# A change to a kernel

A Trainium2 kernel in Tile for eight cores. Each change is traced through the code before it is run; then its result is given, and at the end why.

## The inputs

From the reference program:

~~~python
D_MODEL = 1024
BATCH = 1
SEQ = 2048
DEPTH = 1
MIX_WIDTH = D_MODEL
GLA_HEADS = 4
GLA_DK = 64
GLA_DV = 128
GLA_QK = GLA_HEADS * GLA_DK
GLA_V = GLA_HEADS * GLA_DV
GLA_GATE_RANK = 16
GLA_GATE_NORM = 16.0
HGRN_HEADS = 4
HGRN_DF = 128
HGRN_DV = 128
HGRN_F = HGRN_HEADS * HGRN_DF
HGRN_V = HGRN_HEADS * HGRN_DV
D_FF = 4 * D_MODEL
CHUNK = 64
EPS = 1e-6
IN_SPLITS = (GLA_QK, GLA_QK, GLA_V, GLA_V, GLA_GATE_RANK, HGRN_F, HGRN_F, HGRN_V, HGRN_V)
IN_COLS = sum(IN_SPLITS)
kernel_name = "hybrid_gla_hgrn2_sandwich_block"
_drawn_inputs = setup_float32
def setup_float32(seed: int = 0) -> dict:
    key = jax.random.key(0)
    ks = jax.random.split(key, 16)
    f32 = jnp.float32
    def nrm(k, shape, fan_in):
        return jax.random.normal(k, shape, f32) * (fan_in ** -0.5)
    def gain(k, shape):
        return 1.0 + 0.02 * jax.random.normal(k, shape, f32)
    return {
        "x": jax.random.normal(ks[0], (BATCH, SEQ, D_MODEL), f32),
        "w_in": nrm(ks[1], (DEPTH, D_MODEL, IN_COLS), D_MODEL),
        "w_gk_up": nrm(ks[2], (DEPTH, GLA_GATE_RANK, GLA_QK), GLA_GATE_RANK),
        "b_gk": 0.02 * jax.random.normal(ks[3], (DEPTH, GLA_QK), f32),
        "gla_norm_w": gain(ks[4], (DEPTH, GLA_V)),
        "hgrn_norm_w": gain(ks[5], (DEPTH, HGRN_V)),
        "hgrn_lower_bounds": 0.01 * jax.random.normal(ks[6], (DEPTH + 1, HGRN_F), f32),
        "w_out": nrm(ks[7], (DEPTH, MIX_WIDTH, D_MODEL), MIX_WIDTH),
        "pre_mix_norm": gain(ks[8], (DEPTH, D_MODEL)),
        "post_mix_norm": gain(ks[9], (DEPTH, D_MODEL)),
        "pre_mlp_norm": gain(ks[10], (DEPTH, D_MODEL)),
        "post_mlp_norm": gain(ks[11], (DEPTH, D_MODEL)),
        "w_up": nrm(ks[12], (DEPTH, D_MODEL, D_FF), D_MODEL),
        "w_down": nrm(ks[13], (DEPTH, D_FF, D_MODEL), D_FF),
    }
def setup_float32(seed=0):
    import zlib
    import numpy as np
    out = dict(_drawn_inputs(seed))
    spreads = {}
    factors = {'b_gk': 8.0,
     'gla_norm_w': 74.749,
     'hgrn_norm_w': 70.787,
     'hgrn_lower_bounds': 56.634,
     'post_mix_norm': 10.173,
     'pre_mlp_norm': 41.018,
     'post_mlp_norm': 58.079}
    for name, (base, spread) in spreads.items():
        noise = np.random.default_rng([zlib.crc32(name.encode()), seed]).standard_normal(out[name].shape)
        drawn = base * np.exp(spread * noise) if base else spread * noise
        out[name] = __import__('jax').numpy.asarray(drawn.astype(out[name].dtype))
    for name, factor in factors.items():
        out[name] = (out[name] * factor).astype(out[name].dtype)
    return out
def setup_inputs():
    return {k: jnp.asarray(v).astype(jnp.bfloat16) for k, v in setup_float32(0).items()}
~~~

## The kernel

This version passes the check below. Parts that the changes do not touch are left out, as marked.

~~~python
import contextlib
import numpy as np
import concourse.bass as bass
from concourse import mybir
from concourse.replica_groups import get_cc_xor_peer_info
BF = mybir.dt.bfloat16
F32 = mybir.dt.float32
U16 = mybir.dt.uint16
AF = mybir.ActivationFunctionType
OP = mybir.AluOpType
EPS = 1e-6
GROUPS = [list(range(8))]
GMIN = -10.0
FMIN = float(np.exp(GMIN))
def input_shard_spec():
    return {"x": (None, ("core_a", "core_b", "hbm"), None)}
def kernel(tc, ins, outs):
    nc = tc.nc
    out = outs[0]
    w_in, w_out, w_up, w_dn = ins["w_in"][0], ins["w_out"][0], ins["w_up"][0], ins["w_down"][0]
    act, dve, pe, pool, sp = nc.scalar, nc.vector, nc.tensor, nc.gpsimd, nc.sync
    ENG = mybir.EngineType
# ... lines 23 to 34 left out
    with contextlib.ExitStack() as stack, tc.sbuf_pool(name="sb", bufs=1) as sb, tc.sbuf_pool(name="wp", bufs=8) as wp, \
            tc.sbuf_pool(name="tmp", bufs=2) as tp, tc.psum_pool(name="ps", bufs=4) as ps, \
            tc.manual_schedule(engines={ENG.PE, ENG.Activation, ENG.DVE, ENG.Pool, ENG.SP}):
        vra = sb.tile([8, 128], BF, name="vra")
        vrb = sb.tile([8, 128], BF, name="vrb")
        ident = sb.tile([128, 128], BF, name="ident")
        act.dma_start(out=ident[:], in_=ident_d[:, :])
        act.dma_start(out=vra[:], in_=ins["pre_mix_norm"][0].rearrange("(k p) -> k p", p=128))
        act.preload_act_table_set("natural_log_exp_and_others")
        exbl = sb.tile([128, 8, 12], BF, name="exbl")
        exall = sb.tile([128, 8, 768], BF, name="exall", tag="S1")
        cc = stack.enter_context(tc.collective(replica_groups=GROUPS, shared_outs=[exbl[:], exall[:]], sems=2))
        xt = [sb.tile([128, 1024], BF, name=f"xt{a}", tag=f"xt{a}") for a in range(2)]
        xv = ins["x"][0].rearrange("(a p) d -> a p d", p=128)
        sp.dma_start(out=xt[0][:], in_=xv[0])
        sp.dma_start(out=xt[1][:], in_=xv[1])
        pool.dma_start(out=vrb[:], in_=ins["hgrn_lower_bounds"].rearrange("l (k p) -> (l k) p", p=128))
        vr = sb.tile([18, 128], BF, name="vr")
        r0 = 0
        for nm, n in (("b_gk", 2), ("pre_mlp_norm", 8), ("gla_norm_w", 4), ("hgrn_norm_w", 4)):
            pool.dma_start(out=vr[r0:r0 + n, :], in_=ins[nm][0].rearrange("(k p) -> k p", p=128))
            r0 += n
        wtiles = {}
        def after(dma, dep):
            tc.add_manual_dep(dma.ins, dep.ins.name, mybir.DependencyInfo(mybir.DependencyClass.Sync, mybir.DependencyReason.DATA),
                              reason="keeps the DMA queues short ahead of an exchange")
        def wload(name, c0, n, splits=1, dep=None):
            t = wp.tile([128, 8, 512], BF, name="w", tag="w")
            st = n // splits
            for s in range(splits):
                d = sp.dma_start(out=t[:, :, s * st:(s + 1) * st],
                                 in_=w_in[:, c0 + s * st:c0 + (s + 1) * st].rearrange("(k p) c -> p k c", p=128))
                if dep is not None and s == 0:
                    after(d, dep)
            wtiles[name] = t
        wload("hf", 2064, 512, 2)
        wglr = sb.tile([128, 8, 16], BF, name="wglr")
        sp.dma_start(out=wglr[:], in_=w_in[:, 1536:1552].rearrange("(k p) c -> p k c", p=128))
        wgk = sb.tile([16, 256], BF, name="wgk")
        sp.dma_start(out=wgk[:], in_=ins["w_gk_up"][0])
        wload("qk", 0, 512)
        wload("gv", 512, 512)
        wload("hi", 2576, 512)
        pid = sp.partition_id()
        mrank = sb.tile([128, 8], F32, name="mrank")
        sp.dma_start(out=mrank[:], in_=rank_d[bass.ds(pid, 1)].rearrange("o p r -> (o p) r"))
        maskt = sb.tile([128, 128], U16, name="maskt")
        sp.dma_start(out=maskt[:], in_=mask_d[:, :])
        wload("hq", 1552, 512)
        wload("gg", 1024, 512)
        def load_more(dep):
            wo = []
            for i in range(2):
                t = wp.tile([128, 4, 1024], BF, name="w", tag="w")
                d = sp.dma_start(out=t[:], in_=w_out[i * 512:(i + 1) * 512, :].rearrange("(k p) c -> p k c", p=128))
                if i == 0:
                    after(d, dep)
                wo.append(t)
            pmx = sb.tile([128, 1024], BF, name="pmx")
            sp.dma_start(out=pmx[:], in_=ins["post_mix_norm"][0:1, :].to_broadcast([128, 1024]))
            pml = sb.tile([128, 1024], BF, name="pml")
            sp.dma_start(out=pml[:], in_=ins["post_mlp_norm"][0:1, :].to_broadcast([128, 1024]))
            xp1 = sb.tile([128, 1024], BF, name="xp1", tag="xt1")
            pmx1 = sb.tile([128, 512], BF, name="pmx1", tag="rB")
            pml1 = sb.tile([128, 512], BF, name="pml1", tag="zero")
            pair = sb.tile([128, 128], F32, name="pair", tag="rBh")
            sp.dma_start(out=pair[:], in_=pair_d[:, :])
            for h in range(2):
                rows, c = slice(h * 64, h * 64 + 64), slice(h * 512, h * 512 + 512)
                sp.dma_start(out=xp1[rows, :].rearrange("p (s c) -> p s c", s=2),
                             in_=ins["x"][0, 128:256, c].rearrange("(s t) c -> t s c", s=2))
                sp.dma_start(out=pmx1[rows, :], in_=ins["post_mix_norm"][0:1, c].to_broadcast([64, 512]))
                sp.dma_start(out=pml1[rows, :], in_=ins["post_mlp_norm"][0:1, c].to_broadcast([64, 512]))
            wu = []
            for i in range(8):
                t = wp.tile([128, 8, 512], BF, name="w", tag="w")
                sp.dma_start(out=t[:], in_=w_up[:, i * 512:(i + 1) * 512].rearrange("(k p) c -> p k c", p=128))
                wu.append(t)
            wd = []
            for i in range(8):
                t = wp.tile([128, 4, 1024], BF, name="w", tag="w")
                sp.dma_start(out=t[:], in_=w_dn[i * 512:(i + 1) * 512, :].rearrange("(k p) c -> p k c", p=128))
                wd.append(t)
            return wo, pmx, pml, wu, wd, xp1, pmx1, pml1, pair
        epsb = sb.tile([128, 1], F32, name="epsb")
        dve.memset(epsb[:], EPS)
        oneb = sb.tile([128, 1], F32, name="oneb")
        dve.memset(oneb[:], 1.0)
        ones = sb.tile([128, 128], BF, name="ones")
        dve.memset(ones[:], 1.0 / 128.0)
        zero = sb.tile([128, 256], F32, name="zero", tag="zero")
        dve.memset(zero[:], 0.0)
        warm = ps.tile([128, 256], F32, name="warm", tag="o", bufs=2)
        def warmup(n):
            for _ in range(n):
                pe.matmul(warm[:], lhsT=ones[:], rhs=zero[:].bitcast(BF)[:, 0:256], start=True, stop=True)
        warmup(11)
        sc_all = sb.tile([128, 3, 8, 128], BF, name="sc_all")
        for s in (0, 2):
            pool.memset(sc_all[:, s].bitcast(F32), 0.0)
        s0 = sb.tile([128, 8, 128], BF, name="s0")
        pool.memset(s0[:, 0:4, :].bitcast(F32), 0.0)
        ssx = sb.tile([128, 2, 2], F32, name="ssx")
        rx = sb.tile([128, 2], F32, name="rx")
        vT = sb.tile([128, 34], F32, name="vT")
        xrT = sb.tile([128, 8, 256], BF, name="xrT", tag="kdy")
        xnT = sb.tile([128, 8, 256], BF, name="xnT", tag="xnT")
        xps = {}
        def square_x(a):
            jk = tp.tile([128, 1024], BF, name="jk", tag="f2k", bufs=6)
            act.activation(jk[:, 0:512], xt[a][:, 0:512], AF.Square, accum_out=ssx[:, 0, a:a + 1])
            jk = tp.tile([128, 1024], BF, name="jk", tag="f2k", bufs=6)
            dve.scalar_tensor_tensor(out=jk[:, 512:], in0=xt[a][:, 512:], scalar=1.0, in1=xt[a][:, 512:], op0=OP.mult, op1=OP.mult,
                                     accum_out=ssx[:, 1, a:a + 1])
        def xevac_dve(a, k0, k1):
            dve.tensor_tensor(out=xrT[:, k0:k1, a * 128:(a + 1) * 128], in0=xps[a, k0 // 4][:, k0 % 4:k0 % 4 + k1 - k0],
                              in1=vT[:, k0:k1].unsqueeze(2).to_broadcast([128, k1 - k0, 128]), op=OP.mult)
        def xevac_act(a, k0, k1):
            for k in range(k0, k1):
                act.activation(xrT[:, k, a * 128:(a + 1) * 128], xps[a, k // 4][:, k % 4, :], AF.Copy, scale=vT[:, k:k + 1])
        vps = ps.tile([128, 8], BF, name="vps", tag="s", bufs=2)
        vpl = ps.tile([128, 8], BF, name="vpl", tag="s", bufs=2)
        for a in range(2):
            for hh in range(2):
                p = ps.tile([128, 4, 128], BF, name="xp", tag="z")
# ... lines 160 to 179 left out
        sm = sb.tile([128, 8, 4], F32, name="sm")
# ... lines 181 to 185 left out
        for a in range(2):
            dg = tp.tile([128, 128], BF, name="dg", tag="dg")
# ... lines 188 to 190 left out
        def zpair(wt, c0, xnT=xnT):
            p = ps.tile([128, 2, 256], F32, name="zp", tag="z")
            for j in range(2):
                for k in range(8):
                    pe.matmul(p[:, j, :], lhsT=wt[:, k, c0 + j * 128:c0 + (j + 1) * 128], rhs=xnT[:, k, :], start=(k == 0), stop=(k == 7))
            return p
        bT = sb.tile([128, 6, 256], F32, name="bT", tag="bT")
        kT = sb.tile([128, 6, 256], BF, name="kT")
        qT = sb.tile([128, 6, 256], BF, name="qT")
        gT = sb.tile([128, 6, 256], F32, name="gT", tag="xlt")
        sgf = []
        rB = sb.tile([128, 256], F32, name="rB", tag="rB")
        rBh = sb.tile([128, 256], BF, name="rBh", tag="rBh")
        for pr in range(2):
            p = zpair(wtiles["hf"], pr * 256, xrT)
            if pr == 0:
                rps = ps.tile([128, 256], F32, name="rps", tag="s", bufs=2)
                for a in range(2):
                    pe.matmul(rps[:, a * 128:(a + 1) * 128], lhsT=ones[:], rhs=dgx[a][:], start=True, stop=True)
                dve.tensor_scalar(out=rB[:], in0=rps[:], scalar1=128.0, scalar2=None, op0=OP.mult)
                act.activation(rBh[:], rB[:], AF.Copy)
            s = tp.tile([128, 2, 256], F32, name="sgf", tag="f2k", bufs=6)
            dve.tensor_tensor(out=s[:], in0=p[:], in1=rB[:].unsqueeze(1).to_broadcast([128, 2, 256]), op=OP.mult)
            act.activation(s[:], s[:], AF.Sigmoid)
            sgf.append(s)
            if pr == 0:
                for hh in range(2):
                    ks = slice(hh * 4, hh * 4 + 4)
                    dve.tensor_tensor(out=xnT[:, ks, :], in0=xrT[:, ks, :], in1=rBh[:].unsqueeze(1).to_broadcast([128, 4, 256]), op=OP.mult)
        dve.tensor_tensor(out=sm[:, 5, :], in0=sm[:, 3, :], in1=sm[:, 4, :], op=OP.add)
        dve.reciprocal(sm[:, 5, :], sm[:, 5, :])
        lb = sb.tile([128, 3, 4], F32, name="lb")
        dve.tensor_tensor(out=sm[:, 6, :], in0=sm[:, 3, :], in1=sm[:, 5, :], op=OP.mult)
        dve.tensor_scalar(out=lb[:, 0, :], in0=sm[:, 6, :], scalar1=FMIN, scalar2=None, op0=OP.max)
        dve.tensor_scalar(out=lb[:, 1, :], in0=sm[:, 6, :], scalar1=-1.0, scalar2=1.0, op0=OP.mult, op1=OP.add)
        dve.tensor_scalar(out=lb[:, 2, :], in0=sm[:, 6, :], scalar1=1.0, scalar2=-1.0, op0=OP.mult, op1=OP.add)
        for h in range(4):
            pool.tensor_scalar(out=kT[:, 2 + h, :], in0=sgf[h // 2][:, h % 2, :], scalar1=lb[:, 2, h:h + 1], scalar2=lb[:, 1, h:h + 1],
                               op0=OP.mult, op1=OP.add)
        act.preload_act_table_set("natural_log_exp_and_others")
        pg = ps.tile([16, 256], F32, name="pg", tag="s", bufs=2)
        for k in range(8):
            pe.matmul(pg[:], lhsT=wglr[:, k, :], rhs=xnT[:, k, :], start=(k == 0), stop=(k == 7))
        glrT = sb.tile([16, 256], BF, name="glrT")
        dve.tensor_copy(out=glrT[:], in_=pg[:])
        pk = zpair(wtiles["qk"], 256)
        vps2 = ps.tile([128, 18], BF, name="vps2", tag="s", bufs=2)
        pe.transpose(vps2[:], vr[:], ident[0:18, 0:18])
        dve.tensor_copy(out=vT[:, 24:26], in_=vps2[:, 0:2])
        dve.tensor_copy(out=vT[:, 8:24], in_=vps2[:, 2:18])
        pu = ps.tile([128, 2, 256], F32, name="pu", tag="s", bufs=2)
        for j in range(2):
            pe.matmul(pu[:, j, :], lhsT=wgk[:, j * 128:(j + 1) * 128], rhs=glrT[:], start=True, stop=True)
        def scan(t):
            return dve.tensor_tensor_scan(out=bT[:, t, :], data0=gT[:, t, :], data1=zero[:], initial=0.0, op0=OP.add, op1=OP.add)
        ua = sb.tile([128, 2, 256], F32, name="ua", tag="ua")
        um = sb.tile([128, 2, 256], F32, name="um", tag="um")
        b80 = sb.tile([128, 2], F32, name="b80")
        dve.tensor_scalar(out=b80[:], in0=vT[:, 24:26], scalar1=80.0, scalar2=None, op0=OP.add)
        for h in range(4):
            act.activation(gT[:, 2 + h, :], sgf[h // 2][:, h % 2, :], AF.Ln, bias=lb[:, 0, h:h + 1], scale=lb[:, 1, h:h + 1])
            scan(2 + h)
            if h == 0:
                for j in range(2):
                    dve.tensor_scalar(out=ua[:, j, :], in0=pu[:, j, :], scalar1=vT[:, 24 + j:25 + j], scalar2=-80.0, op0=OP.add, op1=OP.max)
        exb = sb.tile([128, 6], F32, name="exb")
        dve.tensor_copy(out=exb[:, 2:6], in_=bT[:, 2:6, 255])
        act.activation(ua[:], ua[:], AF.Exp, scale=-1.0)
        act.activation(ua[:], ua[:], AF.Ln, bias=oneb[:])
        for j in range(2):
            dve.tensor_scalar(out=um[:, j, :], in0=pu[:, j, :], scalar1=b80[:, j:j + 1], scalar2=0.0, op0=OP.add, op1=OP.min)
        dve.tensor_tensor(out=um[:], in0=um[:], in1=ua[:], op=OP.subtract)
        dve.tensor_scalar(out=gT[:, 0:2, :], in0=um[:], scalar1=1.0 / 16.0, scalar2=GMIN, op0=OP.mult, op1=OP.max)
        kd = sb.tile([128, 6, 256], BF, name="kd", tag="kdy")
        def kexp(t):
            act.activation(kd[:, t, :], bT[:, t, :], AF.Exp, bias=exb[:, t:t + 1], scale=-1.0)
        def kmul(t):
            dve.tensor_tensor(out=kd[:, t, :], in0=kd[:, t, :], in1=kT[:, t, :], op=OP.mult)
        act.copy(kT[:, 0:2, :], pk[:])
        pqz = zpair(wtiles["qk"], 0)
        for t in (2, 3, 4, 5):
# ... lines 272 to 279 left out
        exh = sb.tile([128, 12], BF, name="exh")
        dve.tensor_copy(out=exh[:, 0:6], in_=exb[:])
        dve.tensor_tensor(out=exh[:, 6:12], in0=exb[:], in1=exh[:, 0:6], op=OP.subtract)
        vt = sb.tile([128, 2, 1024], BF, name="vt", tag="vt")
        def values(gi, nm, eng, rows=(0, 1)):
            for a in rows:
                p = ps.tile([128, 512], F32, name="vp", tag="z")
                for k in range(8):
                    pe.matmul(p[:], lhsT=xnT[:, k, a * 128:(a + 1) * 128], rhs=wtiles[nm][:, k, :], start=(k == 0), stop=(k == 7))
                if eng is act:
                    act.copy(vt[:, a, gi * 512:(gi + 1) * 512], p[:])
                else:
                    dve.tensor_copy(out=vt[:, a, gi * 512:(gi + 1) * 512], in_=p[:])
        xlt = sb.tile([128, 4, 6, 256], BF, name="xlt", tag="xlt")
        dq = sb.tile([128, 3, 6, 256], BF, name="dq", tag="S0")
        qd, kg, qg = dq[:, 0], dq[:, 1], dq[:, 2]
        LV = (256, 128, 64, 32)
        xl = {l: xlt[:, li] for li, l in enumerate(LV)}
        HG, GL = slice(2, 6), slice(0, 2)
        fl = lambda ap: ap.rearrange("p t i -> p (t i)")
        last_rel = [None]
        def relative(ts, l, eng):
            n = ts.stop - ts.start
            if n == 2:
                d = tp.tile([128, 512], F32, name="relg", tag="f2k", bufs=6)
            else:
                d = tp.tile([128, 1024], F32, name="rel", tag="rel", bufs=3)
            bv = bT[:, ts, :].rearrange("p t (n l) -> p (t n) l", l=l)
            dv = d[:, 0:n * 256].rearrange("p (m l) -> p m l", l=l)
            m = n * 256 // l
            if l == 16:
                eng.tensor_tensor(out=dv, in0=bv, in1=bv[:, :, 7:8].to_broadcast([128, m, l]), op=OP.subtract)
            else:
                hl = l // 2
                ref = bv[:, :, hl - 1:hl].to_broadcast([128, m, hl])
                eng.tensor_tensor(out=dv[:, :, 0:hl], in0=ref, in1=bv[:, :, 0:hl], op=OP.subtract)
                last_rel[0] = eng.tensor_tensor(out=dv[:, :, hl:], in0=bv[:, :, hl:], in1=ref, op=OP.subtract)
            return d[:, 0:n * 256]
        def expo(ts, l, d):
            if l == 16:
                act.activation(fl(kg[:, ts, :]), d, AF.Exp, scale=-1.0)
                act.activation(fl(qd[:, ts, :]), d, AF.Exp)
            else:
                act.activation(fl(xl[l][:, ts, :]), d, AF.Exp)
        def times(ts, l, half):
            src = (kT, qT)[half]
            if l == 16:
                o = (kg, qd)[half]
                dve.tensor_tensor(out=fl(o[:, ts, :]), in0=fl(o[:, ts, :]), in1=fl(src[:, ts, :]), op=OP.mult)
            elif l == 0:
                dve.tensor_tensor(out=fl(qg[:, ts, :]), in0=fl(qg[:, ts, :]), in1=fl(src[:, ts, :]), op=OP.mult)
            else:
                hl = l // 2
                c = slice(half * hl, half * hl + hl)
                xv = xl[l][:, ts, :].rearrange("p t (n l) -> p (t n) l", l=l)[:, :, c]
                sv = src[:, ts, :].rearrange("p t (n l) -> p (t n) l", l=l)[:, :, c]
                dve.tensor_tensor(out=xv, in0=xv, in1=sv, op=OP.mult)
        relh = {l: relative(HG, l, pool) for l in (16, 32, 64)}
        inc0 = cc.remote_dma_broadcast_einops(exbl[:], exh[:], remote_sem=cc.sems[0], repeat="R p f -> S p R f")
        act.activation(qT[:, 0:2, :], pqz[:], AF.Copy, scale=0.125)
        values(0, "gv", act)
        act.activation(fl(kg[:, HG, :]), relh[16], AF.Exp, scale=-1.0)
        for t in (0, 1):
            kexp(t)
            kmul(t)
        act.activation(fl(qd[:, HG, :]), relh[16], AF.Exp)
        ex = sb.tile([128, 768], BF, name="ex")
        ktok = sb.tile([128, 6, 2, 128], BF, name="ktok")
        dgs = sb.tile([128, 6, 7, 128], BF, name="dgs", tag="dgs")
        bm = sb.tile([128, 15, 6], F32, name="bm")
        bm2 = sb.tile([128, 12, 6], F32, name="bm2")
        lw = sb.tile([128, 7, 6], F32, name="lw")
        def ktrans(pr):
            pt = ps.tile([128, 2, 2, 128], BF, name="ptk", tag="o", bufs=2)
            for j in range(2):
                for a in range(2):
                    pe.transpose(pt[:, j, a, :], kd[:, pr * 2 + j, a * 128:(a + 1) * 128], ident[:])
            dve.tensor_copy(out=ktok[:, pr * 2:pr * 2 + 2], in_=pt[:])
        def states(g0, gts):
            pst = ps.tile([128, 4, 128], F32, name="pst", tag="s", bufs=2)
            for i, t in enumerate(gts):
                if t >= 2:
                    h = t + 2
                    for a in range(2):
                        pe.matmul(pst[:, i, :], lhsT=ktok[:, t, a, :], rhs=vt[:, a, h * 128:(h + 1) * 128], start=(a == 0), stop=(a == 1))
                else:
                    for q in range(2):
                        for a in range(2):
                            h = 2 * t + q
                            pe.matmul(pst[q * 64:(q + 1) * 64, i, :], lhsT=ktok[:, t, a, q * 64:(q + 1) * 64],
                                      rhs=vt[:, a, h * 128:(h + 1) * 128], start=(a == 0), stop=(a == 1))
            n = len(gts)
            return dve.tensor_copy(out=ex[:, g0 * 128:(g0 + n) * 128].rearrange("p (t v) -> p t v", v=128), in_=pst[:, 0:n, :])
        values(1, "hi", dve, (0,))
        ktrans(1)
# ... lines 375 to 383 left out
        cc.wait_inc(cc.sems[0], inc0, acquire=[exbl[:]])
        wload("hg", 3088, 512, 1, pool.memset(bm[:, 8:15, :], 0.0))
        pool.tensor_tensor(out=bm[:, 0:8, :], in0=exbl[:, :, 0:6], in1=exbl[:, :, 6:12], op=OP.add)
        pool.tensor_tensor(out=bm[:, 0:8, :], in0=bm[:, 0:8, :], in1=mrank[:].unsqueeze(2).to_broadcast([128, 8, 6]), op=OP.mult)
        pool.tensor_tensor(out=bm2[:], in0=bm[:, 0:12, :], in1=bm[:, 1:13, :], op=OP.add)
        pool.tensor_tensor(out=bm[:, 0:10, :], in0=bm2[:, 0:10, :], in1=bm2[:, 2:12, :], op=OP.add)
        pool.tensor_tensor(out=lw[:], in0=bm[:, 1:8, :], in1=bm[:, 5:12, :], op=OP.add)
        act.activation(lw[:], lw[:], AF.Exp)
        relh[128] = relative(HG, 128, pool)
        pool.tensor_tensor(out=lw[:], in0=lw[:], in1=mrank[:, 0:7].unsqueeze(2).to_broadcast([128, 7, 6]), op=OP.mult)
        relh[256] = relative(HG, 256, pool)
        inc1 = cc.remote_dma_broadcast_einops(exall[:], ex[:], remote_sem=cc.sems[1], repeat="R p f -> S p R f")
        wo, pmx, pml, wu, wd, xp1, pmx1, pml1, pair = load_more(ex_done)
        relg[32] = relative(GL, 32, dve)
        relg[64] = relative(GL, 64, dve)
        cc.wait_inc(cc.sems[1], inc1, acquire=[exall[:]])
        for t in range(6):
            pool.tensor_tensor(out=dgs[:, t], in0=ident[:].unsqueeze(1).to_broadcast([128, 7, 128]),
                               in1=lw[:, :, t:t + 1].to_broadcast([128, 7, 128]), op=OP.mult)
        expo(HG, 128, relh[128])
        expo(GL, 32, relg[32])
        expo(GL, 64, relg[64])
        relg[128] = relative(GL, 128, dve)
        relg[256] = relative(GL, 256, dve)
        expo(HG, 256, relh[256])
# ... lines 409 to 422 left out
        act.preload_act_table_set("silu_and_others")
        for pr in range(2):
            p = zpair(wtiles["hq"], pr * 256)
            act.activation(qT[:, 2 + pr * 2:4 + pr * 2, :], p[:], AF.Silu)
        sg = sb.tile([128, 8, 256], BF, name="sg", tag="sgt")
        def gates(gi, nm, pr):
            p = zpair(wtiles[nm], pr * 256)
            h = gi * 4 + pr * 2
            act.activation(sg[:, h:h + 2, :], p[:], AF.Silu)
            for j in range(2):
                act.activation(sg[:, h + j, :], sg[:, h + j, :], AF.Copy, scale=vT[:, 16 + h + j:17 + h + j])
        def hslice(h):
            if h < 4:
                return h // 2, slice(64 * (h % 2), 64 * (h % 2) + 64)
            return h - 2, slice(0, 128)
        def scores(tiles, dst):
            p = ps.tile([128, 4, 128], F32, name="scp", tag="s", bufs=2)
            for i, (slot, h) in enumerate(tiles):
                t, pr = hslice(h)
                if slot == 1:
                    pe.matmul(p[:, i, :], lhsT=xl[256][pr, t, 0:128], rhs=xl[256][pr, t, 128:256], start=True, stop=True)
                else:
                    o0 = slot * 64
                    pe.matmul(p[:, i, :], lhsT=kg[pr, t, o0:o0 + 128], rhs=qd[pr, t, o0:o0 + 128], start=True, stop=True)
            for l in (32, 64, 128):
                hl = l // 2
                for i, (slot, h) in enumerate(tiles):
                    t, pr = hslice(h)
                    for m in range(128 // l if slot != 1 else 0):
                        b0 = m * l
                        o0 = slot * 64 + b0
                        pe.matmul(p[b0:b0 + hl, i, b0 + hl:b0 + l], lhsT=xl[l][pr, t, o0:o0 + hl],
                                  rhs=xl[l][pr, t, o0 + hl:o0 + l], start=True, stop=True)
            n = len(tiles)
            if tiles[0][0] == 1:
                dve.tensor_copy(out=dst, in_=p[:, 0:n, :])
            else:
                src = p[:, 0:n, :]
                if len(dst.shape) == 4:
                    src = src.rearrange("p (s h) i -> p s h i", s=2)
                    m = maskt[:].unsqueeze(1).unsqueeze(1).to_broadcast([128, 2, 2, 128])
                else:
                    m = maskt[:].unsqueeze(1).to_broadcast([128, n, 128])
                dve.copy_predicated(dst, m, src)
        def scores_gla(q):
            scores([(s, h) for s in (0, 2) for h in (q, q + 2)], sc_all[:, 0:3:2, q:4:2, :])
        def scores_gla_cross(q):
            scores([(1, h) for h in (q, q + 2)], sc_all[:, 1, q:4:2, :])
        def scores_hgrn(slot):
            scores([(slot, h) for h in range(4, 8)], sc_all[:, slot, 4:8, :])
        def carry(g0, gts):
            pc = ps.tile([128, 4, 128], F32, name="pc", tag="o", bufs=2)
            for i, t in enumerate(gts):
                for r in range(7):
                    pe.matmul(pc[:, i, :], lhsT=dgs[:, t, r, :], rhs=exall[:, r, t * 128:(t + 1) * 128], start=(r == 0), stop=(r == 6))
            if g0 == 2:
                act.copy(s0[:, 4:8, :], pc[:])
            else:
                for q in range(2):
                    act.copy(s0[64 * q:64 * q + 64, q:4:2, :], pc[64 * q:64 * q + 64, 0:2, :])
        gates(0, "gg", 0)
        for l in (16, 32, 64, 128, 0, 256):
            times(HG, l, 1)
        gates(0, "gg", 1)
        scores_gla(0)
        scores_gla(1)
        gates(1, "hg", 0)
        scores_gla_cross(0)
        scores_gla_cross(1)
        carry(0, (0, 1))
        gates(1, "hg", 1)
        act.preload_act_table_set("natural_log_exp_and_others")
        scores_hgrn(0)
        carry(2, (2, 3, 4, 5))
        stack.close()
        yT = sb.tile([128, 8, 256], BF, name="yT", tag="kdy")
        PO = {}
        def attend(a, g):
            po = ps.tile([128, 4, 128], F32, name="po", tag="z")
            c = slice(a * 128, a * 128 + 128)
            for i in range(4):
                h = g * 4 + i
                t, pr = hslice(h)
                for n, slot in enumerate(((0,), (1, 2))[a]):
                    pe.matmul(po[:, i, :], lhsT=vt[:, n, h * 128:(h + 1) * 128], rhs=sc_all[:, slot, h, :], start=(n == 0), stop=False)
                pe.matmul(po[:, i, :], lhsT=s0[:, h, :], rhs=qg[:, t, c], start=False, stop=True)
            sq = tp.tile([128, 512], BF, name="sq", tag="b1k", bufs=6)
            act.activation(sq[:], po[:].rearrange("p j i -> p (j i)"), AF.Square)
            PO[a, g] = (po, sq)
        def headnorm(a, g):
            po, sq = PO[a, g]
            pss = ps.tile([128, 512], F32, name="pss", tag="o", bufs=2)
            pe.matmul(pss[:], lhsT=ones[:], rhs=sq[:], start=True, stop=True)
            ln = tp.tile([128, 512], F32, name="ln", tag="f2k", bufs=6)
            act.activation(ln[:], pss[:], AF.Ln, bias=epsb[:])
            rs = tp.tile([128, 512], BF, name="rs", tag="b1k", bufs=6)
            act.activation(rs[:], ln[:], AF.Exp, scale=-0.5)
            gs = tp.tile([128, 4, 128], BF, name="gs", tag="b1k", bufs=6)
            c = slice(a * 128, a * 128 + 128)
            hs = slice(g * 4, g * 4 + 4)
            dve.tensor_tensor(out=gs[:], in0=rs[:].rearrange("p (j i) -> p j i", i=128), in1=sg[:, hs, c], op=OP.mult)
            dve.tensor_tensor(out=yT[:, hs, c], in0=po[:], in1=gs[:], op=OP.mult)
        mixp = {}
        def mixout(a, g, halves=(0, 1)):
            for hh in halves:
                if (a, hh) not in mixp:
                    mixp[a, hh] = ps.tile([128, 512], F32, name="mixp", tag=("s", "z")[a], bufs=(2, 4)[a])
                for k in range(g * 4, g * 4 + 4):
                    if a == 0:
                        pe.matmul(mixp[a, hh][:], lhsT=yT[:, k, 0:128], rhs=wo[g][:, k % 4, hh * 512:(hh + 1) * 512],
                                  start=(k == 0), stop=(k == 7))
                    else:
                        for e in range(2):
                            pe.matmul(mixp[a, hh][e * 64:e * 64 + 64, :], lhsT=yT[:, k, 128 + hh * 64:192 + hh * 64],
                                      rhs=wo[g][:, k % 4, e * 512:(e + 1) * 512], start=(k == 0), stop=(k == 7))
        attend(0, 0)
        attend(0, 1)
        scores_hgrn(2)
        scores_hgrn(1)
        headnorm(0, 0)
        headnorm(0, 1)
        attend(1, 0)
        attend(1, 1)
        mixout(0, 0, (0,))
        headnorm(1, 0)
        mixout(0, 0, (1,))
        headnorm(1, 1)
        mixout(0, 1)
        hres, hnT = [None, None], [None, None]
        l2s = [sb.tile([128, 1 + a], F32, name=f"l2{a}") for a in range(2)]
        r4s = [sb.tile([128, 1 + a], F32, name=f"r4{a}") for a in range(2)]
        HB = [sb.tile([128, 1024], BF, name=f"hb{a}", tag=("kT", "qT")[a]) for a in range(2)]
        xr = (xt[0], xp1)
        def pieces(a):
            return [(hh, slice(hh * 512, hh * 512 + 512), hh if a else 0) for hh in range(2)]
        def rowsum(a, ssp):
            if a == 0:
                ss = tp.tile([128, 1], F32, name="ss", tag="ss", bufs=4)
                dve.tensor_tensor(out=ss[:], in0=ssp[:, 0:1], in1=ssp[:, 1:2], op=OP.add)
                return ss[:]
            pp = ps.tile([128, 2], F32, name="pp", tag="o", bufs=2)
            pe.matmul(pp[:], lhsT=pair[:], rhs=ssp[:, 0:2], start=True, stop=True)
            return pp[:]
        def res_a(a):
            ssp = tp.tile([128, 2], F32, name="ssp", tag="ssp", bufs=4)
            mw = [tp.tile([128, 512], F32, name="mw", tag="f2k", bufs=6) for hh in range(2)]
            for hh, c, _ in pieces(a):
                q = tp.tile([128, 512], BF, name="jk2", tag="b1k", bufs=6)
                act.activation(q[:], mixp[a, hh][:], AF.Square, accum_out=ssp[:, hh:hh + 1])
                dve.tensor_tensor(out=mw[hh][:], in0=mixp[a, hh][:], in1=pmx1[:] if a else pmx[:, c], op=OP.mult)
            return mw, ssp
        def res_a2(a, mw, ssp):
            ss = rowsum(a, ssp)
            l = tp.tile([128, 2], F32, name="lnv", tag="lnv", bufs=4)
            r = tp.tile([128, 2], F32, name="rst", tag="rst", bufs=4)
            act.activation(l[:, 0:1 + a], ss, AF.Ln, bias=epsb[:], scale=1.0 / 1024)
            act.activation(r[:, 0:1 + a], l[:, 0:1 + a], AF.Exp, scale=-0.5)
            for hh, c, s in pieces(a):
                dve.scalar_tensor_tensor(out=HB[a][:, c], in0=mw[hh][:], scalar=r[:, s:s + 1], in1=xr[a][:, c], op0=OP.mult, op1=OP.add)
            return mw, r
        def res_b(a):
            ht = sb.tile([128, 8, 128], BF, name=f"hnT{a}", tag=("ua", "um")[a])
            for hh in range(2):
                pt = ps.tile([128, 4, 128], BF, name="pt", tag="o", bufs=2)
                for k in range(4):
                    pe.transpose(pt[:, k, :], HB[a][:, (hh * 4 + k) * 128:(hh * 4 + k + 1) * 128], ident[:])
                if a == 0:
                    dve.tensor_tensor(out=ht[:, hh * 4:hh * 4 + 4, :], in0=pt[:],
# ... lines 591 to 596 left out
        def res_c(a, mw, r):
            hr = sb.tile([128, 1024], F32, name=f"hr{a}", tag=("xnT", "sgt")[a])
            for hh, c, s in pieces(a):
                dve.scalar_tensor_tensor(out=hr[:, c], in0=mw[hh][:], scalar=r[:, s:s + 1], in1=xr[a][:, c], op0=OP.mult, op1=OP.add)
            hres[a] = hr
        def res_d(a):
            ssp = tp.tile([128, 2], F32, name="ssp", tag="ssp", bufs=4)
            for hh, c, _ in pieces(a):
                jk = tp.tile([128, 1024], BF, name="jk", tag="f2k", bufs=6)
                act.activation(jk[:, 0:512], hres[a][:, c], AF.Square, accum_out=ssp[:, hh:hh + 1])
            return ssp
        def res_d2(a, ssp):
            ss = rowsum(a, ssp)
            act.activation(l2s[a][:], ss, AF.Ln, bias=epsb[:], scale=1.0 / 1024)
            act.activation(r4s[a][:], l2s[a][:], AF.Exp, scale=-2.0)
            dve.tensor_scalar(out=r4s[a][:], in0=r4s[a][:], scalar1=1.0 / 1024, scalar2=None, op0=OP.mult)
            dve.tensor_scalar(out=l2s[a][:], in0=l2s[a][:], scalar1=-1.0, scalar2=None, op0=OP.mult)
        uT = [sb.tile([128, 32, 128], BF, name=f"uT{a}", tag=("xlt", "bT")[a]) for a in range(2)]
        def up(a, i):
            p = ps.tile([128, 4, 128], F32, name="up", tag="z")
            for f in range(4):
                for k in range(8):
                    pe.matmul(p[:, f, :], lhsT=wu[i][:, k, f * 128:(f + 1) * 128], rhs=hnT[a][:, k, :], start=(k == 0), stop=(k == 7))
            rl = tp.tile([128, 4, 128], BF, name="rl", tag="b1k", bufs=6)
            act.activation(rl[:], p[:], AF.Relu)
            dve.tensor_tensor(out=uT[a][:, i * 4:i * 4 + 4, :], in0=rl[:], in1=rl[:], op=OP.mult)
# ... lines 623 to 641 left out
        stage = [sb.tile([128, 8, n], BF, name=f"stage{i}", tag=t) for i, (n, t) in enumerate(((1024, "S0"), (512, "dgs"), (512, "S1")))]
# ... lines 643 to 651 left out
        PARTS = ((0, ((0, 512), (512, 1024)), ((0, 1024),)),
                 (1, ((0, 512),), ((0, 512),)),
                 (1, ((0, 384), (384, 512)), ((0, 256), (256, 512))))
        with tc.collective(replica_groups=GROUPS, shared_outs=[s[:] for s in stage], sems=4) as cc:
            first, nsem = True, 0
            mwd = sb.tile([128, 1024], F32, name="mwd", tag="vt")
            def finish_part(part):
# ... lines 659 to 664 left out
                else:
                    ss = ps.tile([128, 1], F32, name="pp", tag="z")
# ... lines 667 to 669 left out
                l = tp.tile([128, 2], F32, name="lnv", tag="lnv", bufs=4)
                act.activation(l[:, 0:1], ss, AF.Ln, bias=epsb[:], scale=r4s[a][:, s:s + 1])
                r = tp.tile([128, 2], F32, name="rst", tag="rst", bufs=4)
# ... lines 673 to 695 left out
            ssps = [tp.tile([128, 4], F32, name="sspd", tag="sspd", bufs=3) for _ in PARTS]
            for part, (a, cols, pcs) in enumerate(PARTS):
                s = max(part - 1, 0)
                for i, (c0, c1) in enumerate(cols):
                    p = ps.tile([128, 512], F32, name="dnp", tag=("s", "o")[i], bufs=2)
# ... lines 701 to 711 left out
                    q = tp.tile([128, 512], BF, name="jk2", tag="b1k", bufs=6)
# ... lines 713 to 717 left out
~~~

## The check

Each version is built for the chip and then run in the instruction-level simulator with its race detector on. The run must end, and the outputs must be finite and agree with the reference within bounds. A version can fail by a data race, a semaphore race, a deadlock, NaN or inf, wrong values, a read of memory that it has not written, or a refusal by the build. The simulator fills memory that was never written with NaN and refuses most reads of bytes that still belong to an earlier tile. Tile gives a tile its slot at its first write; tiles of one tag take their slots in the order in which the code first writes them, while other ready work may be reordered; a deadlock over slots is found when the kernel is built. The race detector takes semaphore waits and drains, with what follows from them, as order. Queue order serves between TensorE's matmuls and transposes, except in the row-tile case below; on another engine it does not order a compute instruction's write after an earlier compute instruction's read, whatever the distance. It also counts as data races, when nothing orders them, two engines on one PSUM bank and 32-partition quadrant, reads included; two matmuls from different row tiles of one tiling mode into one bank and quadrant; and two Pool instructions in which different Q7 cores both read or both write the same 16 partitions, the cores being counted from each operand's start partition. A wait on an engine's compute instruction covers its earlier compute instructions. Most reads of SBUF or PSUM bytes last written under another tensor's name are refused, padding included.

## Change 1, to the kernel above

~~~diff
--- before.py
+++ after.py
@@ -68,11 +68,14 @@
                     after(d, dep)
             wtiles[name] = t
         wload("hf", 2064, 512, 2)
-        wglr = sb.tile([128, 8, 16], BF, name="wglr")
-        sp.dma_start(out=wglr[:], in_=w_in[:, 1536:1552].rearrange("(k p) c -> p k c", p=128))
-        wgk = sb.tile([16, 256], BF, name="wgk")
-        sp.dma_start(out=wgk[:], in_=ins["w_gk_up"][0])
+        wglr = sb.tile([128, 8, 32], BF, name="wglr")
+        dve.memset(wglr[:].bitcast(F32), 0.0)
+        sp.dma_start(out=wglr[:, :, 0:16], in_=w_in[:, 1536:1552].rearrange("(k p) c -> p k c", p=128))
+        wgk = sb.tile([128, 256], BF, name="wgk")
+        dve.memset(wgk[:].bitcast(F32), 0.0)
         wload("qk", 0, 512)
+        for j in range(4):
+            sp.dma_start(out=wgk[j * 32:j * 32 + 16, :], in_=ins["w_gk_up"][0])
         wload("gv", 512, 512)
         wload("hi", 2576, 512)
         pid = sp.partition_id()
@@ -228,10 +231,11 @@
             pool.tensor_scalar(out=kT[:, 2 + h, :], in0=sgf[h // 2][:, h % 2, :], scalar1=lb[:, 2, h:h + 1], scalar2=lb[:, 1, h:h + 1],
                                op0=OP.mult, op1=OP.add)
         act.preload_act_table_set("natural_log_exp_and_others")
-        pg = ps.tile([16, 256], F32, name="pg", tag="s", bufs=2)
+        pg = ps.tile([128, 256], F32, name="pg", tag="s", bufs=2)
         for k in range(8):
-            pe.matmul(pg[:], lhsT=wglr[:, k, :], rhs=xnT[:, k, :], start=(k == 0), stop=(k == 7))
-        glrT = sb.tile([16, 256], BF, name="glrT")
+            j = k % 4
+            pe.matmul(pg[j * 32:j * 32 + 32, :], lhsT=wglr[:, k, :], rhs=xnT[:, k, :], start=(k < 4), stop=(k >= 4))
+        glrT = sb.tile([128, 256], BF, name="glrT")
         dve.tensor_copy(out=glrT[:], in_=pg[:])
         pk = zpair(wtiles["qk"], 256)
         vps2 = ps.tile([128, 18], BF, name="vps2", tag="s", bufs=2)
@@ -345,7 +349,6 @@
         act.activation(fl(qd[:, HG, :]), relh[16], AF.Exp)
         ex = sb.tile([128, 768], BF, name="ex")
         ktok = sb.tile([128, 6, 2, 128], BF, name="ktok")
-        dgs = sb.tile([128, 6, 7, 128], BF, name="dgs", tag="dgs")
         bm = sb.tile([128, 15, 6], F32, name="bm")
         bm2 = sb.tile([128, 12, 6], F32, name="bm2")
         lw = sb.tile([128, 7, 6], F32, name="lw")
@@ -397,9 +400,21 @@
         relg[32] = relative(GL, 32, dve)
         relg[64] = relative(GL, 64, dve)
         cc.wait_inc(cc.sems[1], inc1, acquire=[exall[:]])
-        for t in range(6):
-            pool.tensor_tensor(out=dgs[:, t], in0=ident[:].unsqueeze(1).to_broadcast([128, 7, 128]),
-                               in1=lw[:, :, t:t + 1].to_broadcast([128, 7, 128]), op=OP.mult)
+        acc = sb.tile([128, 6, 128], F32, name="acc", tag="dgs")
+        def carry(eng, t):
+            for r in range(7):
+                src, w = exall[:, r, t * 128:(t + 1) * 128], lw[:, r, t:t + 1]
+                if r == 0:
+                    eng.tensor_scalar(out=acc[:, t], in0=src, scalar1=w, scalar2=None, op0=OP.mult)
+                elif r < 6:
+                    eng.scalar_tensor_tensor(out=acc[:, t], in0=src, scalar=w, in1=acc[:, t], op0=OP.mult, op1=OP.add)
+                else:
+                    for q in range(2 if t < 2 else 1):
+                        rows = slice(64 * q, 64 * q + 64) if t < 2 else slice(0, 128)
+                        h = 2 * t + q if t < 2 else t + 2
+                        eng.scalar_tensor_tensor(out=s0[rows, h, :], in0=src[rows], scalar=w[rows], in1=acc[rows, t], op0=OP.mult, op1=OP.add)
+        for t in (0, 1, 2, 3):
+            carry(pool, t)
         expo(HG, 128, relh[128])
         expo(GL, 32, relg[32])
         expo(GL, 64, relg[64])
@@ -435,9 +450,10 @@
             if h < 4:
                 return h // 2, slice(64 * (h % 2), 64 * (h % 2) + 64)
             return h - 2, slice(0, 128)
-        def scores(tiles, dst):
-            p = ps.tile([128, 4, 128], F32, name="scp", tag="s", bufs=2)
-            for i, (slot, h) in enumerate(tiles):
+        def scores(*groups):
+            banks = [ps.tile([128, 4, 128], F32, name="scp", tag="s", bufs=2) for _ in groups]
+            flat = [(p, i, tiles[i]) for i in range(len(groups[0][0])) for p, (tiles, _) in zip(banks, groups)]
+            for p, i, (slot, h) in flat:
                 t, pr = hslice(h)
                 if slot == 1:
                     pe.matmul(p[:, i, :], lhsT=xl[256][pr, t, 0:128], rhs=xl[256][pr, t, 128:256], start=True, stop=True)
@@ -446,54 +462,45 @@
                     pe.matmul(p[:, i, :], lhsT=kg[pr, t, o0:o0 + 128], rhs=qd[pr, t, o0:o0 + 128], start=True, stop=True)
             for l in (32, 64, 128):
                 hl = l // 2
-                for i, (slot, h) in enumerate(tiles):
-                    t, pr = hslice(h)
-                    for m in range(128 // l if slot != 1 else 0):
+                for m in range(128 // l):
+                    for p, i, (slot, h) in flat:
+                        if slot == 1:
+                            continue
+                        t, pr = hslice(h)
                         b0 = m * l
                         o0 = slot * 64 + b0
                         pe.matmul(p[b0:b0 + hl, i, b0 + hl:b0 + l], lhsT=xl[l][pr, t, o0:o0 + hl],
                                   rhs=xl[l][pr, t, o0 + hl:o0 + l], start=True, stop=True)
-            n = len(tiles)
-            if tiles[0][0] == 1:
-                dve.tensor_copy(out=dst, in_=p[:, 0:n, :])
-            else:
-                src = p[:, 0:n, :]
-                if len(dst.shape) == 4:
-                    src = src.rearrange("p (s h) i -> p s h i", s=2)
-                    m = maskt[:].unsqueeze(1).unsqueeze(1).to_broadcast([128, 2, 2, 128])
+            for p, (tiles, dst) in zip(banks, groups):
+                n = len(tiles)
+                if tiles[0][0] == 1:
+                    dve.tensor_copy(out=dst, in_=p[:, 0:n, :])
                 else:
-                    m = maskt[:].unsqueeze(1).to_broadcast([128, n, 128])
-                dve.copy_predicated(dst, m, src)
-        def scores_gla(q):
-            scores([(s, h) for s in (0, 2) for h in (q, q + 2)], sc_all[:, 0:3:2, q:4:2, :])
-        def scores_gla_cross(q):
-            scores([(1, h) for h in (q, q + 2)], sc_all[:, 1, q:4:2, :])
+                    src = p[:, 0:n, :]
+                    if len(dst.shape) == 4:
+                        src = src.rearrange("p (s h) i -> p s h i", s=2)
+                        m = maskt[:].unsqueeze(1).unsqueeze(1).to_broadcast([128, 2, 2, 128])
+                    else:
+                        m = maskt[:].unsqueeze(1).to_broadcast([128, n, 128])
+                    dve.copy_predicated(dst, m, src)
+        def scores_gla():
+            scores(*[([(s, h) for s in (0, 2) for h in (q, q + 2)], sc_all[:, 0:3:2, q:4:2, :]) for q in range(2)])
+        def scores_gla_cross():
+            scores(*[([(1, h) for h in (q, q + 2)], sc_all[:, 1, q:4:2, :]) for q in range(2)])
         def scores_hgrn(slot):
-            scores([(slot, h) for h in range(4, 8)], sc_all[:, slot, 4:8, :])
-        def carry(g0, gts):
-            pc = ps.tile([128, 4, 128], F32, name="pc", tag="o", bufs=2)
-            for i, t in enumerate(gts):
-                for r in range(7):
-                    pe.matmul(pc[:, i, :], lhsT=dgs[:, t, r, :], rhs=exall[:, r, t * 128:(t + 1) * 128], start=(r == 0), stop=(r == 6))
-            if g0 == 2:
-                act.copy(s0[:, 4:8, :], pc[:])
-            else:
-                for q in range(2):
-                    act.copy(s0[64 * q:64 * q + 64, q:4:2, :], pc[64 * q:64 * q + 64, 0:2, :])
+            scores(([(slot, h) for h in range(4, 8)], sc_all[:, slot, 4:8, :]))
         gates(0, "gg", 0)
         for l in (16, 32, 64, 128, 0, 256):
             times(HG, l, 1)
         gates(0, "gg", 1)
-        scores_gla(0)
-        scores_gla(1)
+        scores_gla()
         gates(1, "hg", 0)
-        scores_gla_cross(0)
-        scores_gla_cross(1)
-        carry(0, (0, 1))
+        scores_gla_cross()
+        carry(dve, 4)
+        carry(dve, 5)
         gates(1, "hg", 1)
         act.preload_act_table_set("natural_log_exp_and_others")
         scores_hgrn(0)
-        carry(2, (2, 3, 4, 5))
         stack.close()
         yT = sb.tile([128, 8, 256], BF, name="yT", tag="kdy")
         PO = {}
@@ -509,7 +516,7 @@
             sq = tp.tile([128, 512], BF, name="sq", tag="b1k", bufs=6)
             act.activation(sq[:], po[:].rearrange("p j i -> p (j i)"), AF.Square)
             PO[a, g] = (po, sq)
-        def headnorm(a, g):
+        def headsum(a, g):
             po, sq = PO[a, g]
             pss = ps.tile([128, 512], F32, name="pss", tag="o", bufs=2)
             pe.matmul(pss[:], lhsT=ones[:], rhs=sq[:], start=True, stop=True)
@@ -517,6 +524,9 @@
             act.activation(ln[:], pss[:], AF.Ln, bias=epsb[:])
             rs = tp.tile([128, 512], BF, name="rs", tag="b1k", bufs=6)
             act.activation(rs[:], ln[:], AF.Exp, scale=-0.5)
+            PO[a, g] = (po, rs)
+        def headnorm(a, g):
+            po, rs = PO[a, g]
             gs = tp.tile([128, 4, 128], BF, name="gs", tag="b1k", bufs=6)
             c = slice(a * 128, a * 128 + 128)
             hs = slice(g * 4, g * 4 + 4)
@@ -538,14 +548,18 @@
         attend(0, 0)
         attend(0, 1)
         scores_hgrn(2)
+        headsum(0, 0)
         scores_hgrn(1)
+        headsum(0, 1)
         headnorm(0, 0)
         headnorm(0, 1)
         attend(1, 0)
         attend(1, 1)
         mixout(0, 0, (0,))
+        headsum(1, 0)
         headnorm(1, 0)
         mixout(0, 0, (1,))
+        headsum(1, 1)
         headnorm(1, 1)
         mixout(0, 1)
         hres, hnT = [None, None], [None, None]
~~~

### Trace

1. The hunks in order.
- `wglr` grows to [128, 8, 32] and `wgk` to [128, 256]. Both get a DVE memset, and `wgk` is then filled by four DMAs at partitions 0, 32, 64 and 96.
- `pg` becomes [128, 256] in tag "s", written as four 32-row column tiles. `glrT` becomes [128, 256].
- The tile `dgs` is removed.
- Six `pool.tensor_tensor` builds of `dgs` are replaced by `acc` (F32, tag "dgs") and `carry(eng, t)`. Pool runs t = 0 to 3 at once.
- `scores` takes several groups, takes one "s" bank per group and interleaves them.
- The PE `carry` and its "o" banks go, and DVE runs `carry` for t = 4 and 5.
- `headnorm` is split into `headsum` and `headnorm`, with calls moved.

2. Gate weights: is every byte written before its read? `dve.memset(wglr[:].bitcast(F32), 0.0)` covers 8×32 bf16 = 512 bytes per partition, and the DMA then fills columns 0:16. For `wgk`, the memset covers all 128 partitions and the DMAs fill rows j*32 to j*32+16. Both are overlapping writes of one tile, so Tile orders DMA after memset. The memsets wait on nothing, so SP cannot be held in a cycle. Nothing is left unwritten.

3. Accumulation in `pg`. The loop gives k=0: j=0, start; k=3: j=3, start; k=4: j=0, no start, stop; k=7: j=3, stop. The Trainium skill's PSUM page states that `first_mm` clears the bank only over the quadrants written. Quadrant j is started once and added to once, so the start at k=1 does not clear quadrant 0. The operands use all 128 rows, so these are column tiles and not different row tiles. `dve.tensor_copy(out=glrT[:], in_=pg[:])` reads four fully written quadrants.

4. Is the value the same? Row j*32+c of `glrT` holds the partial sum over k=j and j+4 for c<16, and zero for c from 16 to 31. `wgk` repeats the up weights at each j*32, so the K=128 matmul into `pu` adds the four partials. Only the bf16 rounding changes, and it stays small. The sum is right.

5. Space. `acc` takes 6×128×4 = 3072 bytes where `dgs` took 10752. `stage1` needs 8×512×2 = 8192 in that tag, so the slot shrinks. `wglr` grows by 256 bytes, and `wgk` and `glrT` keep 512 bytes per partition. The total falls.

6. The indices of `carry`. For t=0: r=0 writes `acc[:, 0]`; r=1 to 5 add `exall[:, r, 0:128]` times `lw[:, r, 0:1]`; r=6 writes `s0[0:64, 0]` and `s0[64:128, 1]`. For t=1 the heads are 2 and 3. For t=2 the head is 4 on all rows, and for t=5 it is 7. This matches `hslice`. The other halves of heads 0 to 3 keep the zero from `pool.memset(s0[:, 0:4, :].bitcast(F32), 0.0)`. The weights are F32 [P, 1] scalars and all operands are in SBUF, so Pool has no PSUM operand. `pool.tensor_scalar` with pointer scalars already stands in the code; on `scalar_tensor_tensor` for Pool the Trainium skill does not say.

7. Order of reads of `exall` and `lw`. `cc.wait_inc(cc.sems[1], inc1, acquire=[exall[:]])` precedes every `carry`, and `stack.close()` follows the DVE ones. `lw` comes from Pool's last multiply; Pool and DVE reading it is a plain dependency. `attend` reads `s0` later and gets waits on Pool and DVE. Neither place shows a missing wait.

8. Pool cores inside one t. The r=6, q=1 instruction has `rows = slice(64, 128)` for out, in0, scalar and in1. Counted from the start partition, core 0 takes partitions 64–79 there, while in r=0 to 5 core 4 takes them. Does a wait lie between r=5 and r=6? r=6 reads `acc[rows, t]`, which r=5 wrote, so Tile puts a semaphore wait there, and it covers the earlier Pool instructions. Between q=0 (partitions 0–63) and q=1 (partitions 64–127) no partitions are shared. Inside one t nothing is left open.

9. Pool cores between t=0 and t=1. After q=1 of t=0, the next Pool instruction is t=1, r=0: `eng.tensor_scalar(out=acc[:, t], in0=src, scalar1=w, ...)` on all 128 partitions.
- It reads `exall[:, 0, 128:256]` and `lw[:, 0, 1:2]` and writes `acc[:, 1]`.
- The q=1 instruction reads `exall[64:128, 6, 0:128]`, `lw[64:128, 6, 0:1]` and `acc[64:128, 0]`, and writes `s0[64:128, 1]`.
- No byte is shared with a write on either side.
- Partitions 64–79 are read and written by core 0 in q=1 and by core 4 in r=0; 80–95 by cores 1 and 5, and so on.

The Trainium skill's GPSIMD page states that consecutive Pool instructions are not a barrier between the Q7 cores. Core 4 has no share in the 64-partition instruction and, with no wait between them, may start r=0 of t=1 while core 0 is still on partitions 64–79. The check counts two Pool instructions in which different cores read, or write, the same 16 partitions as a data race when nothing orders them.

10. Does another wait cover it? `exall` was acquired before t=0, and `lw` was ready by then. The first wait of t=1 on shared bytes is r=1 on r=0. The same pair returns at t=1, q=1 against t=2, r=0. From t=2 to t=3 all operands start at partition 0, so it does not occur there. The old Pool work printed here used full-partition operands, so this is new with the change.

11. `scores` and row tiles. Group q=0 holds heads 0 and 2 with rows 0:64; q=1 holds heads 1 and 3 with rows 64:128. Each group has its own bank, so interleaving alternates row tiles between banks and never within one. For each tile the 16-level full write comes first, then l=32, 64, 128, as before. For l=32, m=0, 1, 2, 3 give b0=0, 32, 64, 96. Slot 1 is skipped by `continue`. Two "s" slots serve two banks, first written in creation order, and the DVE copies release them. No cycle and no bank conflict shows.

12. DVE `carry` for t=4, 5. All operands start at partition 0, so no quadrant pairing arises. `acc[:, 4]` and `s0[:, 6]` are apart from Pool's bytes.

13. `headsum` and tag "b1k" (6 slots). The order is sq00, sq01, rs00, rs01, gs00, gs01, then sq10 on sq00's slot, free once its `pss` matmul has run. rs10 takes rs00's slot, which `headnorm(0, 0)` has already read. `pss` uses "o", free of the old `pc`. `PO[a, g] = (po, rs)` is set before `headnorm` reads it. The split is sound.

14. The hidden lines (partly left out: 375–383, 409–422) may touch Pool but lie outside the run of `carry(pool, t)` calls. Arithmetic, slots and space hold. The one likely fault found is step 9: half-partition Pool instructions starting at 64 followed by full ones with no shared byte between them. It lies in the fixed instruction order, so the forecast is a data race. The remaining doubt is whether the builder itself inserts a wait at that point.

Verdict before the run: it fails with a data race (chance of passing: 27 in 100).

### Result

The version was refused by the build.

~~~text
ValueError: I-586: Engine Pool is invalid for TensorScalarPtr instruction. Must be DVE. A scalar_tensor_tensor runs only on the Vector engine (DVE), and the compiler refuses the program. Use nc.vector.scalar_tensor_tensor
~~~

## Trying a fix

The message, I-586, says that `scalar_tensor_tensor` (TensorScalarPtr) runs only on DVE. In `carry`, r=0 uses `eng.tensor_scalar`, but r=1 to 5 and r=6 use `eng.scalar_tensor_tensor`. The added loop `carry(pool, t)` binds `eng` to Pool for t=0 to 3, so its first r=1 emits the refused instruction. That loop set the fault off. A repair can put the multiply-adds on DVE or split them for Pool. A split would keep the half-partition r=6 writes on Pool, with the core overlap of step 9, whereas DVE has no such cores. All six t are therefore taken by DVE, at the place where t=4 and 5 already stand; the carry stays off TensorE. No other printed Pool call uses this instruction.

~~~diff
--- before.py
+++ after.py
@@ -414,6 +414,4 @@
                         h = 2 * t + q if t < 2 else t + 2
                         eng.scalar_tensor_tensor(out=s0[rows, h, :], in0=src[rows], scalar=w[rows], in1=acc[rows, t], op0=OP.mult, op1=OP.add)
-        for t in (0, 1, 2, 3):
-            carry(pool, t)
         expo(HG, 128, relh[128])
         expo(GL, 32, relg[32])
@@ -497,6 +495,6 @@
         gates(1, "hg", 0)
         scores_gla_cross()
-        carry(dve, 4)
-        carry(dve, 5)
+        for t in range(6):
+            carry(dve, t)
         gates(1, "hg", 1)
         act.preload_act_table_set("natural_log_exp_and_others")
~~~

Every `scalar_tensor_tensor` now runs on DVE, and the Pool pairs of step 9 no longer exist. DVE writes `acc` and `s0` after the acquire and before `stack.close()`; heads 0 to 3 get their halves after Pool's memset. Inputs and scalar of each instruction start at the same partition, 0 or 64. `acc` keeps its 3072 bytes. The remaining risk is a fault that the refusal hid, in the column tiles of `pg` or the interleaved `scores`; both appear sound. Chance of passing: 80 in 100.

The patched version passed the check.

The pass confirms that DVE takes the multiply-adds for all six t and that the column tiles of `pg` and the interleaved `scores` hold in the check; the patched version was not run on a chip. The patch cures the fault. It gives up Pool's share of the carry, t=0 to 3. No other printed place needs mending.

## Why change 1 failed

The deciding rule comes from the build's refusal: this fused multiply-add with a tensor as second input is a DVE instruction, whatever its operands. Before the change the kernel kept to this rule, because every printed use of it named `dve`, and Pool built `dgs` with `pool.tensor_tensor` while TensorE summed. The calls `carry(pool, t)`, in which `eng` is Pool, broke it.

On a chip. The build refuses this version, so no program exists and nothing reaches a chip.

The trace in hindsight. Step 6 went wrong. It reached the right instruction, left its legality on Pool open and took comfort from `pool.tensor_scalar`, a different instruction; step 14 then did not count the open point as a risk. In the printed code before the change, `scalar_tensor_tensor` appears only on `dve`, while Pool's compute instructions are `tensor_tensor`, `tensor_scalar` and `memset`. That pattern pointed to a question, though it proves no rule.

Steps 9 and 14 forecast a data race between the q = 1 instruction of t = 0 and the `tensor_scalar` of t = 1. The build stopped before the race detector could look at that pair, and the patched version has no such Pool instructions. The runs therefore neither confirm nor refute the race; it was not the cause of this failure.

To carry over. When a change puts an instruction on an engine on which the printed kernel never runs it, whether by name or through a parameter such as `eng`, settle whether that engine takes that instruction before tracing data or order. A different instruction on the same engine, such as `pool.tensor_scalar` here, is no evidence.
